# A change to a kernel

A Trainium2 kernel in Tile. Each change is traced through the code before it is run; then its result is given, and at the end why.

## The inputs

From the reference program:

~~~python
D_MODEL = 2048
BATCH = 1
SEQ = 1024
DEPTH = 1
DEC_BATCH = 1
DEC_SEQ = 512
PAST_LEN = 128
N_META = 16
MIX_WIDTH = D_MODEL
F_GROUPS = 4
F_GROUP_DIM = 128
F_WIDTH = F_GROUPS * F_GROUP_DIM
MLA_HEADS = 8
Q_LORA = 768
KV_LORA = 512
QK_NOPE = 128
QK_ROPE = 64
V_HEAD = 128
MLA_WIDTH = MLA_HEADS * V_HEAD
ROPE_THETA = 10000.0
DIFF_HEADS = 4
DIFF_QK = 64
DIFF_V = 2 * DIFF_QK
DIFF_WIDTH = DIFF_HEADS * DIFF_V
REL_BUCKETS = 32
REL_MAX_DIST = 128
Q_BLOCK = 128
NORM_EPS = 1e-6
IN_SIZES = [F_WIDTH, Q_LORA, KV_LORA, QK_ROPE,
            DIFF_HEADS * 2 * DIFF_QK, DIFF_HEADS * 2 * DIFF_QK, DIFF_WIDTH, MIX_WIDTH]
IN_WIDTH = sum(IN_SIZES)
IN_SPLITS = [int(v) for v in np.cumsum(IN_SIZES[:-1])]
kernel_name = 'hybrid_fnet_mla_diffattn_encoder'
_drawn_inputs = setup_inputs
def setup_inputs(seed: int = 0) -> dict:
    key = jax.random.key(seed)
    ks = jax.random.split(key, 20)
    nrm = jax.random.normal
    f32 = jnp.float32
    return {
        'x_prompt': nrm(ks[0], (BATCH, SEQ, D_MODEL), f32),
        'x_sample': nrm(ks[1], (DEC_BATCH, DEC_SEQ, D_MODEL), f32),
        'meta_tokens': nrm(ks[2], (N_META, D_MODEL), f32),
        'rel_bias': 0.1 * nrm(ks[3], (REL_BUCKETS, DIFF_HEADS), f32),
        'final_norm': 1.0 + 0.01 * nrm(ks[4], (D_MODEL,), f32),
        'norm_w': 1.0 + 0.01 * nrm(ks[5], (DEPTH, D_MODEL), f32),
        'w_in': nrm(ks[6], (DEPTH, D_MODEL, IN_WIDTH), f32) * D_MODEL ** -0.5,
        'w_fmix': nrm(ks[7], (DEPTH, F_GROUPS, F_GROUP_DIM, F_GROUP_DIM), f32) * F_GROUP_DIM ** -0.5,
        'q_norm': 1.0 + 0.01 * nrm(ks[8], (DEPTH, Q_LORA), f32),
        'w_uq': nrm(ks[9], (DEPTH, Q_LORA, MLA_HEADS * (QK_NOPE + QK_ROPE)), f32) * Q_LORA ** -0.5,
        'kv_norm': 1.0 + 0.01 * nrm(ks[10], (DEPTH, KV_LORA), f32),
        'w_ukv': nrm(ks[11], (DEPTH, KV_LORA, MLA_HEADS * (QK_NOPE + V_HEAD)), f32) * KV_LORA ** -0.5,
        'lam_q1': 0.1 * nrm(ks[12], (DEPTH, DIFF_QK), f32),
        'lam_k1': 0.1 * nrm(ks[13], (DEPTH, DIFF_QK), f32),
        'lam_q2': 0.1 * nrm(ks[14], (DEPTH, DIFF_QK), f32),
        'lam_k2': 0.1 * nrm(ks[15], (DEPTH, DIFF_QK), f32),
        'diff_norm': 1.0 + 0.01 * nrm(ks[16], (DEPTH, DIFF_V), f32),
        'w_o': nrm(ks[17], (DEPTH, MIX_WIDTH, D_MODEL), f32) * MIX_WIDTH ** -0.5,
    }
def setup_inputs(seed=0):
    import zlib
    import numpy as np
    out = dict(_drawn_inputs(seed))
    spreads = {}
    factors = {'rel_bias': 12.562,
     'final_norm': 187.014,
     'norm_w': 8.0,
     'q_norm': 28.314,
     'kv_norm': 30.299,
     'lam_q1': 3.529,
     'lam_q2': 200.0,
     'diff_norm': 200.0}
    for name, (base, spread) in spreads.items():
        noise = np.random.default_rng([zlib.crc32(name.encode()), seed]).standard_normal(out[name].shape)
        drawn = base * np.exp(spread * noise) if base else spread * noise
        out[name] = __import__('jax').numpy.asarray(drawn.astype(out[name].dtype))
    for name, factor in factors.items():
        out[name] = (out[name] * factor).astype(out[name].dtype)
    return out
~~~

## The kernel

This version passes the check below. Parts that the changes do not touch are left out, as marked.

~~~python
import math
import numpy as np
import concourse.bass as bass
from concourse import mybir
from concourse.masks import make_identity
F32 = mybir.dt.float32
F32R = mybir.dt.float32r
AF = mybir.ActivationFunctionType
ALU = mybir.AluOpType
AX = mybir.AxisListType
PSUM = bass.MemoryType.PSUM
DRAM = bass.MemoryType.DRAM
P = 128
D = 2048
NM = 16
KD = D // P
MLA_H = 8
DIFF_H = 4
MLA_SCALE = 1.0 / math.sqrt(192.0)
# ... lines 20 to 22 left out
KINDS = [("cq", 6, False), ("ckv", 4, True), ("kr", 1, True), ("uf", 4, True),
         ("kd", 4, True), ("vd", 4, True), ("qd", 4, False), ("gate", 16, False)]
BLOCK0 = {}
_n = 0
for _name, _c, _m in KINDS:
    BLOCK0[_name] = _n
# ... lines 29 to 41 stand in the diff
        if self.meta:
            return ap[:, 0:self.s]
# ... lines 44 to 52 stand in the diff
        self.nc = tc.nc
        self.ins = ins
        self.outs = outs
        self.scr = [{}, {}]
        self.uid = 0
    def nm(self, s):
        self.uid += 1
        return f"{s}_{self.uid}"
    def t(self, pool, shape, tag, dt=F32, bufs=None):
        kw = {} if bufs is None else {"bufs": bufs}
        return pool.tile(shape, dt, tag=tag, name=self.nm(tag), **kw)
    def split(self, hi, lo, src, scale=None):
        nc = self.nc
        if scale is None:
            nc.scalar.copy(hi, src)
            nc.vector.tensor_tensor(lo, src, hi.bitcast(F32), ALU.subtract)
        else:
            nc.scalar.activation(hi, src, AF.Copy, scale=scale)
            nc.vector.scalar_tensor_tensor(lo, src, scale, hi.bitcast(F32), ALU.mult, ALU.subtract)
    def rms_bcast(self, sp, pp, acc, n, denom, eps, rb, tag="T"):
# ... lines 73 to 75 left out
        ps = self.t(pp, [P, 512], tag, bufs=2)
        for c in range(m):
            nc.tensor.matmul(ps[0:ch, c:c + 1], acc[:, c * ch:(c + 1) * ch], self.ones, start=True, stop=True)
        v = self.t(sp, [P, 16], "rc")
        nc.vector.tensor_scalar(v[0:ch, 0:m], ps[0:ch, 0:m], 1.0 / denom, eps, ALU.mult, ALU.add)
        r = self.t(sp, [P, 16], "rc")
        nc.gpsimd.tensor_tensor(r[0:ch, 0:m], v[0:ch, 0:m], self.mhalf[0:ch, 0:m], ALU.pow)
        for c0 in range(0, m, 4):
            k = min(4, m - c0)
            pb = self.t(pp, [P, 512], tag, bufs=2)
            for c in range(k):
                nc.tensor.transpose(pb[:, c * ch:(c + 1) * ch],
                                    r[0:ch, c0 + c:c0 + c + 1].broadcast_to([ch, P]), self.ident[0:ch, 0:ch])
            nc.scalar.copy(rb[:, c0 * ch:(c0 + k) * ch], pb[:, 0:k * ch])
    def consts(self, cp):
        nc = self.nc
        self.ident = self.t(cp, [P, P], "ident")
# ... lines 93 to 98 stand in the diff
        nc.sync.dma_start(self.vecs, self.ins["vecs"])
        self.g_in = self.vecs[:, 0:16]
        self.g_q = self.vecs[:, 16:22]
        self.g_kv = self.vecs[:, 22:26]
        self.g_out = self.vecs[:, 27:43]
        self.g_d = self.t(cp, [P, 1], "g_d")
        nc.vector.tensor_scalar(self.g_d, self.vecs[:, 26:27], 1.0 - LAM_INIT, 0.5, ALU.mult, ALU.mult)
        lv = self.t(cp, [P, 4, 64], "lv")
        nc.sync.dma_start(lv, self.ins["lamv"].rearrange("a b -> (a b)").unsqueeze(0).broadcast_to([P, 256]).rearrange("p (a b) -> p a b", a=4))
        lp = self.t(cp, [P, 2, 64], "lp")
        nc.vector.tensor_tensor(lp, lv[:, 0:2, :], lv[:, 2:4, :], ALU.mult)
        ls = self.t(cp, [P, 2], "ls")
        nc.vector.tensor_reduce(ls, lp, AX.X, ALU.add)
        le = self.t(cp, [P, 2], "le")
        nc.scalar.activation(le, ls, AF.Exp)
        ld = self.t(cp, [P, 1], "ld")
        nc.vector.tensor_tensor(ld, le[:, 0:1], le[:, 1:2], ALU.subtract)
        self.nlam = self.t(cp, [P, 1], "nlam")
        nc.vector.tensor_scalar(self.nlam, ld, LAM_INIT, -1.0, ALU.add, ALU.mult)
    def scratch(self, dp):
        for g in (G1, G2):
            s = self.scr[g.i]
            nk = 1040 if g.meta else 512
            for name, c, m in KINDS:
                for b in range(c):
                    s[name, b] = self.t(dp, [P, nk if m else g.nq], f"{name}{b}_{g.i}")
            for h in range(MLA_H):
                s["qn", h] = self.t(dp, [P, g.nq], f"qn{h}_{g.i}")
                s["kn", h] = self.t(dp, [P, nk], f"kn{h}_{g.i}")
                s["vm", h] = self.t(dp, [P, nk], f"vm{h}_{g.i}")
            for h in range(MLA_H // 2):
                s["qr", h] = self.t(dp, [P, g.nq], f"qr{h}_{g.i}")
# ... lines 131 to 150 stand in the diff
            return [(ps, 0, 512)], ps
        ps = self.t(pp, [P, 3, 512], "A")
        if n == 1040:
            lst = [(ps[:, 0, 0:348], 0, 348), (ps[:, 1, 0:346], 348, 346), (ps[:, 2, 0:346], 694, 346)]
        else:
            lst = [(ps[:, j, 0:512], 512 * j, 512) for j in range(2)]
        return lst, ps
    def evac(self, dst, lst, rb, off):
        nc = self.nc
        for ps, c, n in lst:
            nc.vector.tensor_tensor(dst[:, c:c + n], ps, rb[:, off + c:off + c + n], ALU.mult)
    def inproj(self, g, xp, wp, sp, pp):
        nc = self.nc
        s = self.scr[g.i]
        one = not g.meta
        n = 1040 if g.meta else 512
        t0 = 0 if g.meta else 1040
        xh = [self.t(xp, [P, n], f"xh{k}", F32R, 1) for k in range(KD)]
# ... lines 169 to 193 stand in the diff
                    if b == 0:
                        sacc = self.t(sp, [P, n], "ssq", bufs=1)
                        nc.scalar.activation(sacc[:, 0:nn], st[:, 0:nn], AF.Square)
                    else:
                        sq = self.t(sp, [P, n], "tmp")
                        nc.scalar.activation(sq[:, 0:nn], st[:, 0:nn], AF.Square)
                        nc.gpsimd.tensor_tensor(sacc[:, 0:nn], sacc[:, 0:nn], sq[:, 0:nn], ALU.add)
                    nc.sync.dma_start(s[name, b], st[:, 0:nn])
                elif name == "gate":
                    th = self.t(sp, [P, n], "tmp")
                    nc.scalar.activation(th[:, 0:nn], st[:, 0:nn], AF.Tanh, scale=0.5)
                    nc.vector.scalar_tensor_tensor(th[:, 0:nn], th[:, 0:nn], 1.0, st[:, 0:nn], ALU.add, ALU.mult)
                    nc.sync.dma_start(s[name, b], th[:, 0:nn])
                elif name == "kr":
                    rt = self.rope_tab(sp, nn, NM if one else 0)
                    ro = self.rope(sp, st, nn, n, rt)
                    nc.sync.dma_start(s[name, b], ro[:, 0:nn])
                else:
                    nc.sync.dma_start(s[name, b], st[:, 0:nn])
            if sacc is not None:
                r2 = self.t(sp, [P, n], "rb2", bufs=1)
                self.rms_bcast(sp, pp, sacc, nn, cnt * 128.0, 1e-6, r2, "A" if one else "T")
                s["r", name] = self.t(self.dp, [P, nn], f"r{name}_{g.i}")
                nc.sync.dma_start(s["r", name], r2[:, 0:nn])
    def rope_tab(self, sp, n, pos0):
        tabs = []
        for j in range(2):
            tb = self.t(sp, [P, n], f"rope{j}", bufs=1)
            self.nc.sync.dma_start(tb, self.ins["rope"][:, j, pos0:pos0 + n])
            tabs.append(tb)
        return tabs
    def rope(self, sp, a, nn, n, tabs):
        nc = self.nc
        sw = self.t(sp, [P, n], "tmp")
        for i, j in enumerate((32, 0, 96, 64)):
            nc.scalar.copy(sw[32 * i:32 * i + 32, 0:nn], a[j:j + 32, 0:nn])
        nc.vector.tensor_tensor(sw[:, 0:nn], sw[:, 0:nn], tabs[1], ALU.mult)
        ro = self.t(sp, [P, n], "tmp")
# ... lines 232 to 272 stand in the diff
        for gi, c, c0, n in parts:
            src = self.scr[gi][name, b]
            if rows is None:
                nc.sync.dma_start(dst[:, c:c + n], src[:, c0:c0 + n])
            else:
                for j in range(2):
                    nc.sync.dma_start(dst[64 * j:64 * j + 64, c:c + n], src[rows:rows + 64, c0:c0 + n])
    def fourier(self, g, sp, pp):
# ... lines 281 to 283 left out
        S = g.s
        R = g.fr * g.fch
        norm = 0.5 / math.sqrt(S * 128.0)
        ft = self.ins[f"fft{g.i}"]
        tabs = []
        for j in range(2):
            tb = self.t(sp, [g.fr, g.fch, 2, h], f"ft{j}", F32R, 1)
            nc.gpsimd.dma_start(tb, ft[j])
            tabs.append(tb)
        cs = self.t(sp, [P, 2, P], "cs", bufs=1)
        nc.sync.dma_start(cs, self.ins["dft"])
        for gi in range(4):
            u = self.t(sp, [P, S], "fu")
            self.load_keys(u, g, "uf", gi)
            wm = self.t(sp, [P, P], "fw")
            nc.sync.dma_start(wm, self.ins["wfmix"][gi])
            ab_ps = self.t(pp, [P, 512], "T", bufs=2)
            for j in range(2):
# ... lines 302 to 316 stand in the diff
                nc.vector.tensor_tensor(x[:, 1:h], u[:, 1:h], u[:, S - 1:h:-1], op)
                if R > h + 1:
                    nc.vector.memset(x[:, h + 1:R], 0.0)
                if j == 0:
# ... lines 321 to 328 stand in the diff
                    for c in range(k):
                        nc.tensor.matmul(ps[0:g.fr, c * P:(c + 1) * P], x[:, (c0 + c) * g.fr:(c0 + c + 1) * g.fr],
# ... lines 331 to 346 stand in the diff
            nc.vector.tensor_tensor(yt, yt, gt, ALU.mult)
            nc.sync.dma_start(s["y", gi], yt)
    def values(self, g, ap, pp, name, b):
        nc = self.nc
        raw = self.t(ap, [P, g.s], "raw")
        self.load_keys(raw, g, name, b)
        v96 = self.t(ap, [P, 3, 32], "v96")
        nc.vector.tensor_copy(v96, raw[:, 0:32].unsqueeze(1).broadcast_to([P, 3, 32]))
        vh = self.t(ap, [g.kc, g.nkc, P], "vh", F32R)
        vl = self.t(ap, [g.kc, g.nkc, P], "vl", F32R)
        vt = self.t(ap, [96, P], "vt", F32R)
        for c0 in range(0, g.nkc, 4):
            ps = self.t(pp, [P, 4, P], "T", bufs=2)
            for c in range(4):
                a = 32 + (c0 + c) * g.kc
                nc.tensor.transpose(ps[0:g.kc, c, :], raw[:, a:a + g.kc], self.ident)
            self.split(vh[:, c0:c0 + 4, :], vl[:, c0:c0 + 4, :], ps[0:g.kc])
        ps = self.t(pp, [P, 4, P], "T", bufs=2)
        nc.tensor.transpose(ps[0:96, 0, :], v96.rearrange("p a b -> p (a b)"), self.ident)
        nc.scalar.copy(vt, ps[0:96, 0, :])
        nc.vector.tensor_tensor(vt[32:64], ps[32:64, 0, :], vt[32:64].bitcast(F32), ALU.subtract)
        return vh, vl, vt
    def pv(self, g, ap, pp, pns, v, out):
# ... lines 370 to 389 stand in the diff
        for c in range(g.nkc):
            nc.tensor.matmul(out, vh[:, c, :], ph[:, c, :], start=(c == 0), stop=False)
            nc.tensor.matmul(out, vh[:, c, :], pl[:, c, :], start=False, stop=False)
            nc.tensor.matmul(out, vl[:, c, :], ph[:, c, :], start=False, stop=False)
        nc.tensor.matmul(out, vt, pt, start=False, stop=True)
    def mla(self, g, ap, pp):
# ... lines 396 to 402 stand in the diff
        nc.scalar.copy(kr, raw)
        nc.vector.tensor_tensor(kr[64:128], raw[64:128], kr[64:128].bitcast(F32), ALU.subtract)
        for h in range(MLA_H):
            raw = self.t(ap, [P, S], "raw")
            self.load_keys(raw, g, "kn", h)
            kh = self.t(ap, [P, S], "kh", F32R)
            kl = self.t(ap, [P, S], "kl", F32R)
            self.split(kh, kl, raw)
            v = self.values(g, ap, pp, "vm", h)
            for q0 in range(0, g.nq, 256):
                qraw = self.t(ap, [P, 2, 256], "qraw", bufs=1)
                nc.sync.dma_start(qraw[:, 0, :], s["qn", h][:, q0:q0 + 256])
                r0 = 64 * (h % 2)
                for j in range(2):
                    nc.sync.dma_start(qraw[64 * j:64 * j + 64, 1, :], s["qr", h // 2][r0:r0 + 64, q0:q0 + 256])
                qh = self.t(ap, [P, 2, 256], "qh", F32R)
                ql = self.t(ap, [P, 2, 256], "ql", F32R)
                self.split(qh, ql, qraw)
                gt = self.t(ap, [P, 256], "gt")
                nc.sync.dma_start(gt, s["gate", 4 + h][:, q0:q0 + 256])
# ... lines 423 to 448 stand in the diff
                nc.vector.tensor_tensor(yt, o[:, 0:256], gt, ALU.mult)
                nc.sync.dma_start(s["y", 4 + h][:, q0:q0 + 256], yt)
    def bias_vectors(self, sp, pp):
        nc = self.nc
        rb = self.t(sp, [32, DIFF_H], "relb", bufs=1)
        nc.sync.dma_start(rb, self.ins["relb"])
        for c in range(4):
            oh = self.t(sp, [32, 516], "oh")
            nc.sync.dma_start(oh, self.ins["onehot"][:, c * 516:(c + 1) * 516])
            st = self.t(sp, [DIFF_H, 516], "bv")
            for c2 in range(2):
                ps = self.t(pp, [P, 512], "T", bufs=2)
                nc.tensor.matmul(ps[0:DIFF_H, 0:258], rb, oh[:, c2 * 258:(c2 + 1) * 258], start=True, stop=True)
                nc.scalar.copy(st[:, c2 * 258:(c2 + 1) * 258], ps[0:DIFF_H, 0:258])
            nc.sync.dma_start(self.bvec[:, c * 516:(c + 1) * 516], st)
    def diff(self, g, ap, pp):
# ... lines 465 to 471 stand in the diff
            base = self.bvec[h:h + 1, 0:1]
            src = bass.AP(base.tensor, base.offset - g.nq - 15 - DELTA0, [[1, P], [1, width]])
            nc.sync.dma_start(bt, src)
            ks = []
            for sub in range(2):
                raw = self.t(ap, [P, S], "raw")
                self.load_keys(raw, g, "kd", h, 64 * sub)
                k2 = self.t(ap, [P, S], f"kd{sub}", F32R, 1)
                nc.scalar.copy(k2, raw)
                nc.vector.tensor_tensor(k2[64:128], raw[64:128], k2[64:128].bitcast(F32), ALU.subtract)
                ks.append(k2)
            v = self.values(g, ap, pp, "vd", h)
            for q0 in range(0, g.nq, 256):
                qraw = self.t(ap, [P, 2, 256], "qraw", bufs=1)
# ... lines 486 to 491 left out
                self.split(qh, ql, qraw[:, :, ::-1])
                gt = self.t(ap, [P, 256], "gt")
                nc.sync.dma_start(gt, s["gate", 12 + h][:, q0:q0 + 256])
                pns = []
                for j in range(2):
                    sl = slice(j * P, (j + 1) * P)
                    b0 = g.nq - 256 - q0 + j * P
# ... lines 499 to 510 stand in the diff
                        nc.scalar.activation(pe, pe, AF.Exp, bias=st[:, 2 + sub:3 + sub], scale=0.125,
                                             accum_out=st[:, 4 + sub:5 + sub])
                        pes.append(pe)
# ... lines 514 to 527 stand in the diff
                nc.scalar.activation(sq, o[:, 0:256], AF.Square)
                og = self.t(ap, [P, 256], "og")
                nc.vector.scalar_tensor_tensor(og, o[:, 0:256], self.g_d, gt[:, ::-1], ALU.mult, ALU.mult)
                rb = self.t(ap, [P, 256], "rbd", bufs=1)
                self.rms_bcast(ap, pp, sq, 256, 128.0, 1e-5, rb)
                yt = self.t(ap, [P, 256], "yt")
                nc.vector.tensor_tensor(yt[:, ::-1], og, rb, ALU.mult)
                nc.sync.dma_start(s["y", 12 + h][:, q0:q0 + 256], yt)
    def outproj(self, units, yp, wp, sp, pp):
        nc = self.nc
        for g, c0 in units:
            s = self.scr[g.i]
            x0 = NM + c0 if g.meta else 1040
# ... lines 541 to 550 stand in the diff
                nc.sync.dma_start(r, self.ins["xt"][d * P:(d + 1) * P, x0:x0 + 512])
                ps = self.t(pp, [P, 512], "A")
                self.project(wp, [(ps, 0, 512)], yh, yl, 0, self.ins["wo"][d], 16, 4)
                nc.vector.tensor_tensor(r, r, ps, ALU.add)
# ... lines 555 to 565 stand in the diff
                nc.sync.dma_start(self.outs[g.i][d * P:(d + 1) * P, c0:c0 + 512], res[d])
    def run(self):
        tc = self.tc
        def pool(name, bufs=2, **kw):
            if "space" not in kw:
                kw["reuse_waits"] = "tile"
            return tc.tile_pool(name=name, bufs=bufs, **kw)
        with pool("dram", 1, space=DRAM) as dp, pool("const", 1) as cp:
# ... lines 574 to 605 stand in the diff
    r = ((b + 0x7FF + ((b >> 12) & 1)) & 0xFFFFF000).astype(np.uint32)
    hi = r.view(np.float32)
    return hi, (a - hi).astype(np.float32)
def _constants():
    c = {}
# ... lines 611 to 613 left out
    c["rope"] = np.stack([np.concatenate([cos] * 4), np.concatenate([-sin, sin, -sin, sin])], 1)
# ... lines 615 to 617 left out
    for g in (G1, G2):
        s = np.arange(g.fr * g.fch)
        t = np.arange(1, g.half + 1)
        th = 2.0 * np.pi * ((s[:, None] * t[None, :]) % g.s) / g.s
        tabs = []
        for f in (np.cos, np.sin):
            tab = f(th)
            tab[g.half + 1:] = 0.0
            hl = np.stack(_hilo(tab), 1)
# ... lines 627 to 638 left out
def _layout(i):
    a = {}
    meta, xp, xs = (np.asarray(i[k]) for k in ("meta_tokens", "x_prompt", "x_sample"))
# ... lines 642 to 644 left out
    for name, c, _ in KINDS:
# ... lines 646 to 651 left out
    rope = [192 * h + 128 + j for h in range(8) for j in range(64)]
    a["wuq"] = _blocks(np.asarray(i["w_uq"])[0], nope + rope, 6)
    a["wukv"] = _blocks(np.asarray(i["w_ukv"])[0], list(range(2048)), 4)
    a["wo"] = _blocks(np.asarray(i["w_o"])[0], list(range(2048)), 16)
    a["wfmix"] = np.ascontiguousarray(np.asarray(i["w_fmix"])[0])
    vec = [np.asarray(i[k])[0].reshape(-1, 128) for k in ("norm_w", "q_norm", "kv_norm", "diff_norm")]
    vec.append(np.asarray(i["final_norm"]).reshape(-1, 128))
# ... lines 659 to 662 left out
    return a
def build(shapes):
    import concourse.bacc as _bacc
    import concourse.tile as _tile
    nc = _bacc.Bacc("TRN2", target_bir_lowering=False, num_devices=1)
# ... lines 668 to 674 stand in the diff
    from concourse.bass_utils import run_bass_kernel_spmd as _run
    arrays = _layout(inputs)
    nc = build({k: v.shape for k, v in arrays.items()})
    r = _run(nc, [{f"in_{k}_dram": v for k, v in arrays.items()}], core_ids=[0])
    return tuple(np.ascontiguousarray(r.results[0][f"out_{n}_dram"].T)[None] for n in range(2))
~~~

## The check

Each version is built for the chip and then run in the instruction-level simulator with its race detector on. The run must end, and the outputs must be finite and agree with the reference within bounds. A version can fail by a data race, a semaphore race, a deadlock, NaN or inf, wrong values, a read of memory that it has not written, or a refusal by the build. The simulator fills memory that was never written with NaN and refuses most reads of bytes that still belong to an earlier tile. Tile gives a tile its slot at its first write; tiles of one tag take their slots in the order in which the code first writes them, while other ready work may be reordered; a deadlock over slots is found when the kernel is built.

## Change 1, to the kernel above

~~~diff
--- before.py
+++ after.py
@@ -29,13 +29,13 @@
     _n += _c
 NBLK = _n
 class Group:
-    def __init__(self, i, s, nq, meta, chunk, nchunk, sc, sw, fr, fch, fw):
+    def __init__(self, i, s, nq, meta, chunk, nchunk, sc, fr, fch, fw):
         self.i = i
         self.s = s
         self.nq = nq
         self.meta = meta
         self.kc, self.nkc = chunk, nchunk
-        self.sc, self.sw = sc, sw
+        self.sc = sc
         self.fr, self.fch, self.fw = fr, fch, fw
         self.half = s // 2
     def view(self, ap, dense=False):
@@ -44,9 +44,9 @@
         n = self.sc[0][2]
         if dense:
             return ap.rearrange("p (a b) -> p a b", a=2)
-        return ap.rearrange("p (a b) -> p a b", a=2)[:, :, 0:n]
-G1 = Group(0, 1040, 1024, True, 126, 8, [(1024, 1024, 16), (0, 0, 512), (512, 512, 512)], 1536, 105, 5, 260)
-G2 = Group(1, 528, 512, False, 124, 4, [(0, 0, 264), (512, 264, 264)], 1024, 89, 3, 264)
+        return ap[:, 0:1024].rearrange("p (a b) -> p a b", a=2)[:, :, 0:n]
+G1 = Group(0, 1040, 1024, True, 126, 8, [(1024, 1024, 16), (0, 0, 512), (512, 512, 512)], 105, 5, 260)
+G2 = Group(1, 528, 512, False, 124, 4, [(0, 0, 264), (512, 264, 264)], 89, 3, 264)
 class K:
     def __init__(self, tc, ins, outs):
         self.tc = tc
@@ -93,6 +93,8 @@
         make_identity(nc, self.ident)
         self.ones = self.t(cp, [P, 1], "ones")
         nc.vector.memset(self.ones, 1.0)
+        self.zero = self.t(cp, [P, 1], "zero")
+        nc.vector.memset(self.zero, 0.0)
         self.mhalf = self.t(cp, [P, 16], "mhalf")
         nc.vector.memset(self.mhalf, -0.5)
         self.vecs = self.t(cp, [P, 43], "vecs")
@@ -131,20 +133,24 @@
             for b in range(16):
                 s["y", b] = self.t(dp, [P, g.nq], f"y{b}_{g.i}")
         self.bvec = self.t(dp, [DIFF_H, NDELTA], "bvec")
+    def load_w(self, wp, wsrc, k0, n):
+        wr = self.t(wp, [P, 4, P], "wr")
+        wh = self.t(wp, [P, 4, P], "wh", F32R)
+        wl = self.t(wp, [P, 4, P], "wl", F32R)
+        self.nc.sync.dma_start(wr[:, 0:n, :], wsrc[:, k0:k0 + n, :])
+        self.split(wh[:, 0:n, :], wl[:, 0:n, :], wr[:, 0:n, :])
+        return wh, wl
+    def piece(self, w, accs, xh, xl, off, k0, n, nk):
+        wh, wl = w
+        for kk in range(n):
+            k = k0 + kk
+            for ip, (w, x) in enumerate(((wh, xh), (wh, xl), (wl, xh))):
+                for ps, c, m in accs:
+                    self.nc.tensor.matmul(ps, w[:, kk, :], x[k][:, off + c:off + c + m],
+                                          start=(k == 0 and ip == 0), stop=(k == nk - 1 and ip == 2))
     def project(self, wp, accs, xh, xl, off, wsrc, nk, step):
-        nc = self.nc
         for k0 in range(0, nk, step):
-            wr = self.t(wp, [P, 4, P], "wr")
-            wh = self.t(wp, [P, 4, P], "wh", F32R)
-            wl = self.t(wp, [P, 4, P], "wl", F32R)
-            nc.sync.dma_start(wr[:, 0:step, :], wsrc[:, k0:k0 + step, :])
-            self.split(wh[:, 0:step, :], wl[:, 0:step, :], wr[:, 0:step, :])
-            for kk in range(step):
-                k = k0 + kk
-                for ip, (w, x) in enumerate(((wh, xh), (wh, xl), (wl, xh))):
-                    for ps, c, n in accs:
-                        nc.tensor.matmul(ps, w[:, kk, :], x[k][:, off + c:off + c + n],
-                                         start=(k == 0 and ip == 0), stop=(k == nk - 1 and ip == 2))
+            self.piece(self.load_w(wp, wsrc, k0, step), accs, xh, xl, off, k0, step, nk)
     def accs(self, pp, n, one):
         if one:
             ps = self.t(pp, [P, 512], "A")
@@ -169,25 +175,34 @@
         xl = [self.t(xp, [P, n], f"xl{k}", F32R, 1) for k in range(KD)]
         acc = self.t(sp, [P, n], "ssq", bufs=1)
         rb = self.t(sp, [P, n], "rb", bufs=1)
-        for k in range(KD):
-            xr = self.t(sp, [P, n], "stage")
-            nc.sync.dma_start(xr, self.ins["xt"][k * P:(k + 1) * P, t0:t0 + n])
-            self.split(xh[k], xl[k], xr, self.g_in[:, k:k + 1])
-            if k == 0:
-                nc.scalar.activation(acc, xr, AF.Square)
-            else:
-                sq = self.t(sp, [P, n], "tmp")
-                nc.scalar.activation(sq, xr, AF.Square)
-                eng = nc.vector if k % 2 else nc.gpsimd
-                eng.tensor_tensor(acc, acc, sq, ALU.add)
+        early = 1 if one else 2
+        firsts = [self.accs(pp, g.nq, one)[0] for _ in range(early)]
+        for k0 in range(0, KD, 4):
+            ws = [self.load_w(wp, self.ins["win"][b], k0, 4) for b in range(early)] if k0 == 0 else None
+            for k in range(k0, k0 + 4):
+                xr = self.t(sp, [P, n], "stage")
+                nc.sync.dma_start(xr, self.ins["xt"][k * P:(k + 1) * P, t0:t0 + n])
+                self.split(xh[k], xl[k], xr, self.g_in[:, k:k + 1])
+                if k == 0:
+                    nc.scalar.activation(acc, xr, AF.Square)
+                else:
+                    sq = self.t(sp, [P, n], "tmp")
+                    nc.scalar.activation(sq, xr, AF.Square)
+                    nc.gpsimd.tensor_tensor(acc, acc, sq, ALU.add)
+            for b in range(early):
+                w = ws[b] if ws else self.load_w(wp, self.ins["win"][b], k0, 4)
+                self.piece(w, firsts[b], xh, xl, NM if g.meta else 0, k0, 4, KD)
         self.rms_bcast(sp, pp, acc, n, float(D), 1e-6, rb, "A" if one else "T")
         for name, cnt, m in KINDS:
             nn = n if m else g.nq
             off = NM if (g.meta and not m) else 0
             sacc = None
             for b in range(cnt):
-                lst, _ = self.accs(pp, nn, one)
-                self.project(wp, lst, xh, xl, off, self.ins["win"][BLOCK0[name] + b], KD, 4)
+                if name == "cq" and b < early:
+                    lst = firsts[b]
+                else:
+                    lst, _ = self.accs(pp, nn, one)
+                    self.project(wp, lst, xh, xl, off, self.ins["win"][BLOCK0[name] + b], KD, 4)
                 st = self.t(sp, [P, n], "stage")
                 self.evac(st, lst, rb, off)
                 if name in ("cq", "ckv"):
@@ -232,41 +247,41 @@
         nc.vector.tensor_tensor(ro[:, 0:nn], a[:, 0:nn], tabs[0], ALU.mult)
         nc.vector.tensor_tensor(ro[:, 0:nn], ro[:, 0:nn], sw[:, 0:nn], ALU.add)
         return ro
-    def upproj(self, g, xp, wp, sp, pp):
+    def upproj(self, g, name, xp, wp, sp, pp):
         nc = self.nc
         s = self.scr[g.i]
-        one = not g.meta
-        for name, kk, nn, gam in (("cq", 6, g.nq, self.g_q), ("ckv", 4, 1040 if g.meta else 512, self.g_kv)):
-            hs, ls = [], []
-            for k in range(kk):
-                raw = self.t(sp, [P, nn], "stage")
-                nc.sync.dma_start(raw, s[name, k])
-                hi = self.t(xp, [P, nn], f"{name}h{k}", F32R, 1)
-                lo = self.t(xp, [P, nn], f"{name}l{k}", F32R, 1)
-                self.split(hi, lo, raw, gam[:, k:k + 1])
-                hs.append(hi)
-                ls.append(lo)
-            rb = self.t(sp, [P, nn], f"r{name}", bufs=1)
-            nc.sync.dma_start(rb, s["r", name])
-            if name == "cq":
-                tabs = self.rope_tab(sp, nn, NM)
-                for b in range(12):
-                    lst, _ = self.accs(pp, nn, one)
-                    self.project(wp, lst, hs, ls, 0, self.ins["wuq"][b], 6, 3)
-                    st = self.t(sp, [P, nn], "stage")
-                    self.evac(st, lst, rb, 0)
-                    if b < 8:
-                        nc.sync.dma_start(s["qn", b], st)
-                    else:
-                        ro = self.rope(sp, st, nn, nn, tabs)
-                        nc.sync.dma_start(s["qr", b - 8], ro)
+        isq = name == "cq"
+        kk, nn, gam = (6, g.nq, self.g_q) if isq else (4, 1040 if g.meta else 512, self.g_kv)
+        step = 3 if isq else 4
+        hs, ls = [], []
+        for k in range(kk):
+            raw = self.t(sp, [P, nn], "stage")
+            nc.sync.dma_start(raw, s[name, k])
+            hi = self.t(xp, [P, nn], f"uh{k}", F32R, 1)
+            lo = self.t(xp, [P, nn], f"ul{k}", F32R, 1)
+            self.split(hi, lo, raw, gam[:, k:k + 1])
+            hs.append(hi)
+            ls.append(lo)
+        rb = self.t(sp, [P, nn], "rb", bufs=1)
+        nc.sync.dma_start(rb, s["r", name])
+        if isq:
+            tabs = self.rope_tab(sp, nn, NM)
+        cuts = [(0, 348), (348, 346), (694, 346)] if nn == 1040 else [(c, 512) for c in range(0, nn, 512)]
+        for b in range(12 if isq else 16):
+            src = self.ins["wuq" if isq else "wukv"][b]
+            ws = [self.load_w(wp, src, k0, step) for k0 in range(0, kk, step)]
+            st = self.t(sp, [P, nn], "stage")
+            for c, m in cuts:
+                ps = self.t(pp, [P, 512], "A")
+                for i, w in enumerate(ws):
+                    self.piece(w, [(ps[:, 0:m], c, m)], hs, ls, 0, i * step, step, kk)
+                nc.vector.tensor_tensor(st[:, c:c + m], ps[:, 0:m], rb[:, c:c + m], ALU.mult)
+            if not isq:
+                nc.sync.dma_start(s["vm" if b % 2 else "kn", b // 2], st)
+            elif b < 8:
+                nc.sync.dma_start(s["qn", b], st)
             else:
-                for b in range(16):
-                    lst, _ = self.accs(pp, nn, one)
-                    self.project(wp, lst, hs, ls, 0, self.ins["wukv"][b], 4, 4)
-                    st = self.t(sp, [P, nn], "stage")
-                    self.evac(st, lst, rb, 0)
-                    nc.sync.dma_start(s["vm" if b % 2 else "kn", b // 2], st)
+                nc.sync.dma_start(s["qr", b - 8], self.rope(sp, st, nn, nn, tabs))
     def load_keys(self, dst, g, name, b, rows=None):
         nc = self.nc
         parts = [(0, 0, 0, 1040)] if g.meta else [(0, 0, 0, 16), (1, 16, 0, 512)]
@@ -302,15 +317,9 @@
                 nc.tensor.matmul(ab_ps[:, j * P:(j + 1) * P], cs[:, j, :], wm, start=True, stop=True)
             ab = self.t(sp, [P, 2, P], "fab")
             nc.scalar.activation(ab, ab_ps[:, 0:256].rearrange("p (a b) -> p a b", a=2), AF.Copy, scale=norm)
-            gt = self.t(sp, [P, g.nq], "fg")
+            gt = self.t(sp, [P, g.nq], "fg", bufs=1)
             nc.sync.dma_start(gt, s["gate", gi])
-            ys = []
-            if g.meta:
-                yps = [self.t(pp, [P, 3, 512], "A") for _ in range(2)]
-                outs = [[y[:, 0, 0:260], y[:, 1, 0:260]] for y in yps]
-            else:
-                yp = self.t(pp, [P, g.sw], "S")
-                outs = [[yp[:, 512 * j:512 * j + 264]] for j in range(2)]
+            zs = []
             for j in range(2):
                 x = self.t(sp, [P, R], "fx")
                 op = ALU.add if j == 0 else ALU.subtract
@@ -321,8 +330,8 @@
                     nc.vector.tensor_copy(x[:, 0:h + 1:h], u[:, 0:h + 1:h])
                 else:
                     nc.vector.memset(x[:, 0:h + 1:h], 0.0)
-                zh = self.t(sp, [g.fr, g.fch, P], "fzh", F32R)
-                zl = self.t(sp, [g.fr, g.fch, P], "fzl", F32R)
+                zh = self.t(sp, [g.fr, g.fch, P], f"fzh{j}", F32R)
+                zl = self.t(sp, [g.fr, g.fch, P], f"fzl{j}", F32R)
                 for c0 in range(0, g.fch, 4):
                     k = min(4, g.fch - c0)
                     ps = self.t(pp, [P, 512], "T", bufs=2)
@@ -331,16 +340,18 @@
                                          ab[:, j, :], start=True, stop=True)
                     self.split(zh[:, c0:c0 + k, :], zl[:, c0:c0 + k, :],
                                ps[0:g.fr, 0:k * P].rearrange("p (a b) -> p a b", a=k))
-                for c in range(g.fch):
-                    for ip, (z, hl) in enumerate(((zh, 0), (zh, 1), (zl, 0))):
-                        for q, o in enumerate(outs[j]):
-                            nc.tensor.matmul(o, z[:, c, :], tabs[j][:, c, hl, q * g.fw:(q + 1) * g.fw],
+                zs.append((zh, zl))
+            ys = [self.t(sp, [P, h], f"fy{j}") for j in range(2)]
+            for q in range(0, h, g.fw):
+                yp = self.t(pp, [P, 1536], "S")
+                for j, (zh, zl) in enumerate(zs):
+                    o = yp[:, 512 * j:512 * j + g.fw]
+                    for c in range(g.fch):
+                        for ip, (z, hl) in enumerate(((zh, 0), (zh, 1), (zl, 0))):
+                            nc.tensor.matmul(o, z[:, c, :], tabs[j][:, c, hl, q:q + g.fw],
                                              start=(c == 0 and ip == 0), stop=(c == g.fch - 1 and ip == 2))
-                y = self.t(sp, [P, h], f"fy{j}")
-                for q, o in enumerate(outs[j]):
-                    nc.scalar.copy(y[:, q * g.fw:(q + 1) * g.fw], o)
-                ys.append(y)
-            yt = self.t(sp, [P, g.nq], "fyt")
+                    nc.scalar.copy(ys[j][:, q:q + g.fw], o)
+            yt = self.t(sp, [P, g.nq], "fyt", bufs=1)
             n1 = h - NM + 1
             nc.vector.tensor_tensor(yt[:, 0:n1], ys[0][:, NM - 1:h], ys[1][:, NM - 1:h], ALU.subtract)
             nc.vector.tensor_tensor(yt[:, g.nq - 1:n1 - 1:-1], ys[0][:, 0:h - 1], ys[1][:, 0:h - 1], ALU.add)
@@ -370,20 +381,19 @@
         nc = self.nc
         vh, vl, vt = v
         ph = self.t(ap, [g.kc, g.nkc, 256], "ph", F32R)
-        pl = self.t(ap, [g.kc, g.nkc, 256], "pl", F32R)
+        pl = self.t(ap, [g.kc, g.nkc, 256], "pl", F32R, 1)
         pt = self.t(ap, [96, 256], "pt", F32R)
         for j in range(2):
             for c0 in range(0, g.nkc, 4):
                 ps = self.t(pp, [P, 4, P], "T", bufs=2)
                 for c in range(4):
-                    a = (c0 + c) * g.kc
-                    nc.tensor.transpose(ps[0:g.kc, c, :], pns[j][:, a:a + g.kc], self.ident)
+                    a = 32 + (c0 + c) * g.kc
+                    nc.tensor.transpose(ps[0:g.kc, c, :], pns[j][0][:, a:a + g.kc], self.ident)
                 sl = slice(j * P, (j + 1) * P)
                 self.split(ph[:, c0:c0 + 4, sl], pl[:, c0:c0 + 4, sl], ps[0:g.kc])
         ps = self.t(pp, [P, 4, P], "T", bufs=2)
-        a = g.kc * g.nkc
         for j in range(2):
-            nc.tensor.transpose(ps[0:96, j, :], pns[j][:, a:a + 96], self.ident)
+            nc.tensor.transpose(ps[0:96, j, :], pns[j][1].rearrange("p a b -> p (a b)"), self.ident)
         pv2 = pt.rearrange("p (a b) -> p a b", a=2)
         nc.scalar.copy(pv2, ps[0:96, 0:2, :])
         nc.vector.tensor_tensor(pv2[64:96], ps[64:96, 0:2, :], pv2[64:96].bitcast(F32), ALU.subtract)
@@ -396,7 +406,6 @@
         nc = self.nc
         s = self.scr[g.i]
         S = g.s
-        n32 = g.kc * g.nkc
         raw = self.t(ap, [P, S], "raw")
         self.load_keys(raw, g, "kr", 0)
         kr = self.t(ap, [P, S], "kr", F32R, 1)
@@ -423,26 +432,25 @@
                 pns = []
                 for j in range(2):
                     sl = slice(j * P, (j + 1) * P)
-                    ps = self.t(pp, [P, g.sw], "S")
+                    ps = self.t(pp, [P, 1536], "S")
                     passes = [(qh[:, 0, sl], kh), (qh[:, 0, sl], kl), (ql[:, 0, sl], kh),
                               (qh[:, 1, sl], kr), (ql[:, 1, sl], kr)]
                     for ip, (q, k) in enumerate(passes):
                         for c, k0, n in g.sc:
                             nc.tensor.matmul(ps[:, c:c + n], q, k[:, k0:k0 + n], start=(ip == 0), stop=(ip == 4))
-                    sv = g.view(ps)
                     st = self.t(ap, [P, 4], "st")
-                    nc.vector.tensor_reduce(st[:, 0:1], sv, AX.X if g.meta else AX.XY, ALU.max)
+                    pe = self.t(ap, [P, S], "pe", bufs=4)
+                    nc.vector.tensor_tensor_reduce(g.view(pe, True), g.view(ps),
+                                                   g.view(self.zero.broadcast_to([P, S]), True),
+                                                   1.0, -3.0e38, ALU.add, ALU.max, accum_out=st[:, 0:1])
                     nc.gpsimd.tensor_scalar(st[:, 1:2], st[:, 0:1], -MLA_SCALE, 0.0, ALU.mult, ALU.add)
-                    pe = self.t(ap, [P, S], "pe")
-                    nc.scalar.activation(g.view(pe, True), sv, AF.Exp,
-                                         bias=st[:, 1:2], scale=MLA_SCALE, accum_out=st[:, 2:3])
+                    nc.scalar.activation(pe, pe, AF.Exp, bias=st[:, 1:2], scale=MLA_SCALE, accum_out=st[:, 2:3])
                     nc.vector.reciprocal(st[:, 3:4], st[:, 2:3])
-                    pn = self.t(ap, [P, n32 + 96], "pn")
-                    nc.gpsimd.tensor_scalar(pn[:, 0:n32], pe[:, 32:S], st[:, 3:4], 0.5, ALU.mult, ALU.mult)
-                    nc.gpsimd.tensor_scalar(pn[:, n32:].rearrange("p (a b) -> p a b", a=3),
-                                            pe[:, 0:32].unsqueeze(1).broadcast_to([P, 3, 32]),
+                    p96 = self.t(ap, [P, 3, 32], "p96", bufs=4)
+                    nc.gpsimd.tensor_scalar(p96, pe[:, 0:32].unsqueeze(1).broadcast_to([P, 3, 32]),
                                             st[:, 3:4], 0.5, ALU.mult, ALU.mult)
-                    pns.append(pn)
+                    nc.gpsimd.tensor_scalar(pe[:, 32:S], pe[:, 32:S], st[:, 3:4], 0.5, ALU.mult, ALU.mult)
+                    pns.append((pe, p96))
                 o = self.t(pp, [P, 512], "V")
                 self.pv(g, ap, pp, pns, v, o[:, 0:256])
                 yt = self.t(ap, [P, 256], "yt")
@@ -465,7 +473,6 @@
         nc = self.nc
         s = self.scr[g.i]
         S = g.s
-        n32 = g.kc * g.nkc
         width = S + g.nq - P
         for h in range(DIFF_H):
             bt = self.t(ap, [P, width], "bt", bufs=1)
@@ -499,12 +506,12 @@
                     st = self.t(ap, [P, 9], "sd")
                     pes = []
                     for sub in range(2):
-                        ps = self.t(pp, [P, g.sw], "S")
+                        ps = self.t(pp, [P, 1536], "S")
                         for ip, q in enumerate((qh, ql)):
                             for c, k0, n in g.sc:
                                 nc.tensor.matmul(ps[:, c:c + n], q[:, sub, sl], ks[sub][:, k0:k0 + n],
                                                  start=(ip == 0), stop=(ip == 1))
-                        pe = self.t(ap, [P, S], "pe")
+                        pe = self.t(ap, [P, S], "pe", bufs=4)
                         nc.vector.tensor_tensor_reduce(g.view(pe, True), g.view(ps), g.view(bt[:, b0:b0 + S], True),
                                                        1.0, -3.0e38, ALU.add, ALU.max, accum_out=st[:, sub:sub + 1])
                         nc.gpsimd.tensor_scalar(st[:, 2 + sub:3 + sub], st[:, sub:sub + 1], -0.125, 0.0, ALU.mult, ALU.add)
@@ -514,14 +521,13 @@
                     nc.vector.reciprocal(st[:, 6:8], st[:, 4:6])
                     nc.vector.tensor_tensor(st[:, 8:9], st[:, 7:8], self.nlam, ALU.mult)
                     nc.gpsimd.tensor_scalar(pes[0], pes[0], st[:, 6:7], 1.0, ALU.mult, ALU.mult)
-                    pn = self.t(ap, [P, n32 + 96], "pn")
-                    nc.vector.scalar_tensor_tensor(pn[:, 0:n32], pes[1][:, 32:S], st[:, 8:9], pes[0][:, 32:S],
-                                                   ALU.mult, ALU.add)
-                    nc.vector.scalar_tensor_tensor(pn[:, n32:].rearrange("p (a b) -> p a b", a=3),
-                                                   pes[1][:, 0:32].unsqueeze(1).broadcast_to([P, 3, 32]), st[:, 8:9],
+                    p96 = self.t(ap, [P, 3, 32], "p96", bufs=4)
+                    nc.vector.scalar_tensor_tensor(p96, pes[1][:, 0:32].unsqueeze(1).broadcast_to([P, 3, 32]), st[:, 8:9],
                                                    pes[0][:, 0:32].unsqueeze(1).broadcast_to([P, 3, 32]),
                                                    ALU.mult, ALU.add)
-                    pns.append(pn)
+                    nc.vector.scalar_tensor_tensor(pes[1][:, 32:S], pes[1][:, 32:S], st[:, 8:9], pes[0][:, 32:S],
+                                                   ALU.mult, ALU.add)
+                    pns.append((pes[1], p96))
                 o = self.t(pp, [P, 512], "V")
                 self.pv(g, ap, pp, pns, v, o[:, 0:256])
                 sq = self.t(ap, [P, 256], "sq", bufs=1)
@@ -541,10 +547,10 @@
             yh = [self.t(yp, [P, 512], f"yh{e}", F32R, 1) for e in range(16)]
             yl = [self.t(yp, [P, 512], f"yl{e}", F32R, 1) for e in range(16)]
             for e in range(16):
-                raw = self.t(sp, [P, 512], "oraw")
+                raw = self.t(sp, [P, 512], "stage")
                 nc.sync.dma_start(raw, s["y", e][:, c0:c0 + 512])
                 self.split(yh[e], yl[e], raw)
-            ssq = self.t(sp, [P, 512], "ossq", bufs=1)
+            ssq = self.t(sp, [P, 512], "ssq", bufs=1)
             res = []
             for d in range(16):
                 r = self.t(yp, [P, 512], f"res{d}", bufs=1)
@@ -555,11 +561,11 @@
                 if d == 0:
                     nc.scalar.activation(ssq, r, AF.Square)
                 else:
-                    sq = self.t(sp, [P, 512], "osq")
+                    sq = self.t(sp, [P, 512], "tmp")
                     nc.scalar.activation(sq, r, AF.Square)
                     nc.vector.tensor_tensor(ssq, ssq, sq, ALU.add)
                 res.append(r)
-            rb = self.t(sp, [P, 512], "orb", bufs=1)
+            rb = self.t(sp, [P, 512], "rb", bufs=1)
             self.rms_bcast(sp, pp, ssq, 512, float(D), 1e-6, rb, "A")
             for d in range(16):
                 nc.vector.scalar_tensor_tensor(res[d], res[d], self.g_out[:, d:d + 1], rb, ALU.mult, ALU.mult)
@@ -574,32 +580,38 @@
             self.dp = dp
             self.consts(cp)
             self.scratch(dp)
-            with pool("ps1", 2, space=PSUM) as pp:
-                with pool("x1", 1) as xp, pool("w1", 3) as wp, pool("s1", 2) as sp:
-                    self.inproj(G1, xp, wp, sp, pp)
-                with pool("x1b", 1) as xp, pool("w1b", 3) as wp, pool("s1b", 2) as sp:
-                    self.upproj(G1, xp, wp, sp, pp)
-                    self.bias_vectors(sp, pp)
-                with pool("f1", 2) as fp:
-                    self.fourier(G1, fp, pp)
-            with pool("ps2s", 1, space=PSUM) as pp, pool("ps2a", 2, space=PSUM) as pa:
-                with pool("x2", 1, side="right") as xp, pool("w2", 2, side="right") as wp, pool("s2", 2, side="right") as sp:
-                    with pool("a1", 2) as ap:
-                        self.mla(G1, ap, pp)
-                    with pool("a1d", 2) as ap:
-                        self.diff(G1, ap, pp)
-                    self.inproj(G2, xp, wp, sp, pa)
-                with pool("x2b", 1, side="right") as xp, pool("w2b", 3, side="right") as wp, pool("s2b", 2, side="right") as sp:
-                    self.upproj(G2, xp, wp, sp, pa)
-            with pool("ps3s", 1, space=PSUM) as pp, pool("ps3o", 2, space=PSUM) as po:
-                with pool("y", 1, side="right") as yp, pool("wo", 2, side="right") as wp, pool("so", 2, side="right") as sp:
-                    with pool("f2", 2) as fp:
-                        self.fourier(G2, fp, pp)
-                    with pool("a2", 2) as ap:
-                        self.mla(G2, ap, pp)
-                    with pool("a2d", 2) as ap:
-                        self.diff(G2, ap, pp)
-                    self.outproj([(G1, 0), (G1, 512), (G2, 0)], yp, wp, sp, po)
+            with pool("w", 3, side="right") as wp:
+                with pool("ps1", 2, space=PSUM) as pp, pool("s1", 2, side="right") as sp:
+                    with pool("x1", 1, side="right") as xp:
+                        self.inproj(G1, xp, wp, sp, pp)
+                        self.bias_vectors(sp, pp)
+                with pool("ps2", 1, space=PSUM) as pp, pool("ps2a", 2, space=PSUM) as pa:
+                    with pool("s1b", 2, side="right") as sp:
+                        with pool("d1", 2) as ap:
+                            self.diff(G1, ap, pp)
+                        with pool("f1", 2) as fp:
+                            self.fourier(G1, fp, pp)
+                        with pool("x1q", 1, side="right") as xp:
+                            self.upproj(G1, "cq", xp, wp, sp, pa)
+                        with pool("x1k", 1, side="right") as xp:
+                            self.upproj(G1, "ckv", xp, wp, sp, pa)
+                    with pool("s2", 2, side="right") as sp:
+                        with pool("m1", 2) as ap:
+                            self.mla(G1, ap, pp)
+                        with pool("x2", 1, side="right") as xp:
+                            self.inproj(G2, xp, wp, sp, pa)
+                        with pool("d2", 2) as ap:
+                            self.diff(G2, ap, pp)
+                        with pool("f2", 2) as fp:
+                            self.fourier(G2, fp, pp)
+                        with pool("x2q", 1, side="right") as xp:
+                            self.upproj(G2, "cq", xp, wp, sp, pa)
+                        with pool("x2k", 1, side="right") as xp:
+                            self.upproj(G2, "ckv", xp, wp, sp, pa)
+                        with pool("m2", 2) as ap:
+                            self.mla(G2, ap, pp)
+                        with pool("y", 1, side="right") as yp:
+                            self.outproj([(G1, 0), (G1, 512), (G2, 0)], yp, wp, sp, pa)
 def _hilo(a):
     a = np.asarray(a, np.float32)
     b = a.view(np.uint32).astype(np.uint64)
@@ -668,7 +680,7 @@
     ins = {k: nc.dram_tensor(f"in_{k}_dram", s, F32, kind="ExternalInput").ap() for k, s in shapes.items()}
     outs = [nc.dram_tensor(f"out_{n}_dram", s, F32, kind="ExternalOutput").ap()
             for n, s in enumerate(((D, 1024), (D, 512)))]
-    with _tile.TileContext(nc) as tc:
+    with _tile.TileContext(nc, schedule_with_timeline_sim=True) as tc:
         K(tc, ins, outs).run()
     return nc
 def kernel(**inputs):
~~~

### Trace

1. The hunks in order.
   - `Group` loses `sw`, and `view` cuts to 1024 columns first.
   - A constant `zero` [128,1] is added.
   - `project` is split into `load_w` and `piece`.
   - `inproj` opens `firsts` in tag "A" and accumulates them during the x load. The square sum moves wholly to gpsimd.
   - `upproj` takes a name and uses tags `uh`, `ul`, `rb`, with one-bank "A" pieces.
   - `fourier` keeps `zs` and uses "S" per q.
   - `pv` reads `(pe, p96)`, and `pl` has one buffer.
   - `mla` evacuates scores with `tensor_tensor_reduce`. `diff` normalises in place.
   - `outproj` tags are renamed.
   - `run` has new pools and a new order, and the timeline scheduler flag is set.

2. PSUM banks. In `ps1`, "A" is [128,3,512], 3 banks times 2 = 6, and "T" is 2, so 8. In `ps2`, "S" has 1536 fp32 = 3 banks, "V" 1 and "T" 2; `ps2a` "A" is 512 fp32 times 2 = 2. The total is 8. All later users of `pa` ask for [P,512]: `accs` with `one`, `upproj`, `outproj`, and `rms_bcast` with "A". `upproj(G1)` no longer calls `accs`, so no three-bank "A" reaches `pa`. Exactly full, and it fits.

3. `firsts` for G1. Two "A" tiles hold both slots. Does anything need a third before one is freed? `rms_bcast` is called with "T" there. Its matmuls stand before cq b=2, the next "A" first write. `evac(st, firsts[0], rb, off)` needs only `rb`, then frees the slot. The chain closes.

4. `firsts` for G2. One "A" slot is held from k=0 until evac, and evac waits on `rb` from `rms_bcast(..., "A")`. Inside, `ps` takes the second slot. `v` reads it, its last reader. `pb` then needs a slot while `firsts[0]` still holds the first. Would `pb` wait for the slot held by `firsts[0]`? That would be a cycle, because evac needs `rb`, which needs `pb`. Slots come from a free pool, and the slot of `ps` is free after `v`. `pb` is written by PE after `r`, which depends on `v`. With n=512 any further `pb` waits only on the scalar copy. No cycle, although the point rests on free-pool allocation rather than strict rotation. cq b=1 first writes "A" after these in code order.

5. Early accumulation. `BLOCK0["cq"]` is 0, so `win[b]` with b=0,1 is the right block. The offset is 16 for G1 and 0 for G2, as in the later loop's `off`. k0=0: start at k=0, ip=0. k0=8: k 8..11, neither flag. k0=12: k=15, ip=2 gives stop. Two groups interleave, but each has its own three-bank tile and each chunk its own bank, so the Trainium skill's rule in "PSUM — Partial Sum Buffer", that one group's first matmul clears the bits of its whole bank, harms no other group. `xh[k]` is split before the piece that reads it.

6. Weight slots. At k0=0, `ws` holds two of three; each is released after its piece. In `upproj` cq, two loads of step 3 are held for two cuts, leaving one for prefetch. `piece` with i=1 has k0=3 and reaches k=5=nk-1. ckv has one load of 4. Only `wh[:, 0:n, :]` is written and only `kk<n` is read. In `piece` the loop rebinds `w` after unpacking, which is harmless.

7. `upproj` cuts. For 1040: 348+346+346. For 1024: two of 512. For 512: one. Each has its own tile and `st` is fully written before its DMA. `rb` is [P,nn] from `s["r", name]` of the same width. `tabs` exists when `isq`. The "stage" pair serves loads and results; every holder has a finished consumer chain.

8. `sacc` and `acc` share "ssq" with one buffer. `acc` is last read by `rms_bcast` before `sacc` is first written, after evac needing `rb`. No cycle.

9. `tensor_tensor_reduce` in `mla`. Input 0 is PSUM, input 1 is `zero` in SBUF, output SBUF: one PSUM input, which the Trainium skill's PSUM page allows. G1: `ps[:, 0:1040]`, written at 0..511, 512..1023, 1024..1039. G2: the first 1024 as two by 512, cut to 264, matching writes at 0 and 512. The broadcast zero splits as 2 by 264 with step 0, the same shape as `pe`. Adding 0 and taking the maximum gives the old value. `zero` is memset in `consts`. The in-place exp over `pe` yields the dense layout the old code had.

10. Normalisation. `p96` reads `pe[:, 0:32]` and the next op changes only columns 32 and up, so Pool's unsynchronised cores meet no overlap. In `pv`, `a = 32 + (c0 + c) * g.kc`: G1 last is 32+7*126=914, ending at 1040; G2 last is 32+3*124=404, ending at 528. The old `pn` column 0 was `pe` column 32, so the same elements arrive. In `diff`, `pes[0]` is scaled first, then `p96`, then `pes[1]` in place from its own elements at equal addresses.

11. `pe` slots. `diff` uses four per q0. The first two `pes[1]` tiles stay until `pv`, and both `pes[0]` are free after their combine. The next q0 needs only freed slots or waits for `pv` already in code. `p96` has four, using two. `pl` with one buffer waits for the earlier matmuls, which need nothing newer.

12. `fourier`. G1: q = 0, 260; h=520. G2: q = 0 only. j gives banks 0 and 1 of "S", both copied out before reuse. `ys[j]` is covered entirely. `zs` has separate tags per j, so both stay alive. `fg` and `fyt` with one buffer only serialise.

13. Space, tightest phase `inproj(G1)`: x1 32*4160=133120; s1 nine of 4160=37440 plus bias 8256 and small 160; w nine of 2048=18432; constants about 2600. That is about 200000 against about 212,800. It fits by about 13 KB. d1 is about 106000 beside roughly 50000 of w, s1b and constants, f1 about 95000, y 98304: all fit. Right-side pools close in last-in order.

14. Order of work. `bias_vectors` precedes `diff(G1)`. `diff` and `fourier` use only `inproj` results. `upproj(G1)` of both names precedes `mla(G1)`; the G2 meta keys from group 0 exist too. `outproj` comes after all of y 0..15. `bt` is read by a hand-built access pattern on `base.tensor`, the tensor `bias_vectors` wrote; its writer now stands closer. The order still comes from tracking on that tensor, a small remaining doubt.

15. Weighing. No certain fault stands. The riskiest new access is `pb` in `rms_bcast` for G2 while `firsts[0]` holds an "A" slot; `nc.vector.tensor_scalar(v[0:ch, 0:m], ps[0:ch, 0:m], ...)` frees the other slot and closes it. A slot deadlock there would be the first alternative. The forecast is a pass.

Verdict before the run: it passes the check (chance of passing: 82 in 100).

### Result

The version passed the check.

## Why change 1 passed

A near version deadlocked:

~~~text
DeadlockException: Deadlock detected!
Tile rope0_3741_20668 (needed by I-20669, InstDMACopy from kernel.py::237) is waiting for a slot of tag 'rope0' of pool 's2' (bufs=1); all of that tag's slots are held by rope0_2887_16786.
Tile rope1_3742_20670 (needed by I-20671, InstDMACopy from kernel.py::237) is waiting for a slot of tag 'rope1' of pool 's2' (bufs=1); all of that tag's slots are held by rope1_2888_16788.
Tile A_2733_16018 (needed by I-16019, InstMatmult from kernel.py::78) is waiting for a slot of tag 'A' of pool 'ps2a' (bufs=2); all of that tag's slots are held by A_2676_15762, A_2677_15763.
[cut]
~~~

From that version to this one:

~~~diff
--- before.py
+++ after.py
@@ -176,5 +176,5 @@
         acc = self.t(sp, [P, n], "ssq", bufs=1)
         rb = self.t(sp, [P, n], "rb", bufs=1)
-        early = 2
+        early = 1 if one else 2
         firsts = [self.accs(pp, g.nq, one)[0] for _ in range(early)]
         for k0 in range(0, KD, 4):
~~~

The tightest place is `inproj(G2)`, which runs on `pa`. There "A" has `bufs=2`, and `rms_bcast` is also called with "A". The first-block accumulator in `firsts` keeps its slot until `self.evac(st, lst, rb, off)`, and that evacuation needs the `rb` made by `rms_bcast`.

`early = 1 if one else 2` keeps one accumulator for G2. The second slot serves `ps` in `rms_bcast`. It is free again once `v` has been computed, and `pb` can take it. `rb` is then filled and the evacuation frees the first slot.

The near version had `early = 2` for both groups. Its message shows this: `A_2733_16018`, first written by an `InstMatmult` at the line of the `ps[0:ch, c:c + 1]` matmul, waits while `A_2676_15762` and `A_2677_15763` hold both slots of `ps2a`. Those are the two `firsts` of G2: their numbers are consecutive, and between `firsts` and `ps` the code names 24 weight tiles, 16 `xr` and 15 `sq`, 55 in all, which puts `ps` at 2677 + 56 = 2733. They wait for `rb`, and `rb` waits for `A_2733`. The rope entries likely follow from that stall, because `rope0_2887` and `rope0_3741` carry later numbers.

For G1, `early` is 2 with two "A" slots, but `rms_bcast` is called with "T", so no cycle forms.

The deciding rule, that a tile holds its slot until its last access, read or write, fits the code's tag counts and the message.

The trace in hindsight. Step 4 decided it: it followed `ps`, `v`, `pb` and the evacuation round the two "A" slots. It rested on free-pool slot reuse. The pass supports that, since `pb` under strict rotation would meet the slot held by `firsts`. Its count of `pb` tiles rested on left-out lines of `rms_bcast`.

One false step, 14: "`diff` and `fourier` use only `inproj` results". `diff` also reads `self.bvec`, written by `bias_vectors`, as the same step later says. The harm is nil, since `bias_vectors` runs before it.

Step 13's sums recount: 133120 + 37440 + 8256 + 160 + 18432 + 2600 = 200008 of about 212,800. The pass settles in the simulator the doubt about `bt` and its ordering; a chip run is not run.

To carry over. When accumulators are opened early and released by an evacuation that needs a later result, count the slots of their tag against every tile of that same tag needed to make that result, separately for each pool and group that calls the code.
